# A change to a kernel

A Trainium2 kernel in raw Bass. Each change is traced through the code before it is run; then its result is given, and at the end why.

## The inputs

From the reference program:

~~~python
D_MODEL = 1024
BATCH = 1
SEQ = 128
DEPTH = 2
DEC_BATCH = 1
DEC_SEQ = 512
PAST_LEN = 128
GRID_W = 64
N_HEADS = 8
HEAD_DIM = 64
W_ATT = N_HEADS * HEAD_DIM
NA_ROWS = 8
NA_COLS = 16
NA_SPAN = 2 * NA_COLS
ROPE_BASE = 10000.0
Q_BLOCK = 128
W_CONV = 512
CONV_K = 31
W_POOL = 512
POOL_WINDOWS = (2, 4, 8, 16)
POOL_GROUP = W_POOL // len(POOL_WINDOWS)
W_SGU = 512
SGU_GROUPS = 4
SGU_GROUP_W = W_SGU // SGU_GROUPS
SGU_CHUNK = 128
N_BRANCH = 4
BRANCH_W = 512
N_EXPERTS = 16
EC_CAPACITY = 2
D_EXPERT = 1024
EPS = 1e-6
NEG_INF = -1e30
IN_SIZES = (W_ATT, W_ATT, W_ATT, 2 * W_CONV, W_POOL, W_SGU, W_SGU, N_BRANCH * D_MODEL)
D_IN = sum(IN_SIZES)
IN_SPLITS = tuple(int(s) for s in np.cumsum(IN_SIZES)[:-1])
kernel_name = "hybrid_diffusion_parallel_mixer_step"
_drawn_inputs = setup_inputs
def setup_inputs(seed: int = 0) -> dict:
    key = jax.random.key(seed)
    ks = iter(jax.random.split(key, 40))
    nrm = lambda shape, s: jax.random.normal(next(ks), shape, jnp.float32) * s
    D = D_MODEL
    return {
        'x_prompt': nrm((BATCH, SEQ, D), 1.0),
        'x_sample': nrm((DEC_BATCH, DEC_SEQ, D), 1.0),
        'cache_k': nrm((DEC_BATCH, DEPTH, N_HEADS, PAST_LEN, HEAD_DIM), 1.0),
        'cache_v': nrm((DEC_BATCH, DEPTH, N_HEADS, PAST_LEN, HEAD_DIM), 1.0),
        'c': nrm((DEC_BATCH, D), 1.0),
        'c_ctx': nrm((D,), 1.0),
        'w_ada': nrm((DEPTH, D, 6 * D), 0.5 * D ** -0.5),
        'b_ada': nrm((DEPTH, 6 * D), 0.02),
        'norm1_g': 1.0 + nrm((DEPTH, D), 0.02),
        'w_in': nrm((DEPTH, D, D_IN), D ** -0.5),
        'rpb': nrm((DEPTH, N_HEADS, 2 * NA_ROWS - 1, 2 * NA_COLS - 1), 0.1),
        'conv_w': nrm((DEPTH, CONV_K, W_CONV), CONV_K ** -0.5),
        'conv_b': nrm((DEPTH, W_CONV), 0.02),
        'conv_ln_g': 1.0 + nrm((DEPTH, W_CONV), 0.02),
        'conv_ln_b': nrm((DEPTH, W_CONV), 0.02),
        'pool_w': nrm((DEPTH, len(POOL_WINDOWS), POOL_GROUP, POOL_GROUP), POOL_GROUP ** -0.5),
        'pool_scale': 1.0 + nrm((DEPTH, W_POOL), 0.02),
        'sgu_ln_g': 1.0 + nrm((DEPTH, W_SGU), 0.02),
        'sgu_ln_b': nrm((DEPTH, W_SGU), 0.02),
        'sgu_w': nrm((DEPTH, SGU_GROUPS, SGU_CHUNK, SGU_CHUNK), SGU_CHUNK ** -0.5),
        'sgu_b': 1.0 + nrm((DEPTH, SGU_GROUPS, SGU_CHUNK), 0.02),
        'w_branch': nrm((DEPTH, N_BRANCH, BRANCH_W, D), BRANCH_W ** -0.5),
        'w_out': nrm((DEPTH, D, D), D ** -0.5),
        'norm2_g': 1.0 + nrm((DEPTH, D), 0.02),
        'w_router': nrm((DEPTH, D, N_EXPERTS), D ** -0.5),
        'w1': nrm((DEPTH, N_EXPERTS, D, D_EXPERT), D ** -0.5),
        'w3': nrm((DEPTH, N_EXPERTS, D, D_EXPERT), D ** -0.5),
        'w2': nrm((DEPTH, N_EXPERTS, D_EXPERT, D), D_EXPERT ** -0.5),
        'final_g': 1.0 + nrm((D,), 0.02),
    }
def setup_inputs(seed=0):
    import zlib
    import numpy as np
    out = dict(_drawn_inputs(seed))
    spreads = {}
    factors = {'cache_k': 3.915,
     'cache_v': 3.288,
     'norm1_g': 2.902,
     'rpb': 8.0,
     'conv_b': 7.116,
     'conv_ln_g': 8.0,
     'conv_ln_b': 21.395,
     'pool_scale': 8.0,
     'sgu_ln_g': 8.0,
     'sgu_ln_b': 8.0,
     'sgu_b': 8.0,
     'norm2_g': 6.863,
     'final_g': 7.448}
    for name, (base, spread) in spreads.items():
        noise = np.random.default_rng([zlib.crc32(name.encode()), seed]).standard_normal(out[name].shape)
        drawn = base * np.exp(spread * noise) if base else spread * noise
        out[name] = __import__('jax').numpy.asarray(drawn.astype(out[name].dtype))
    for name, factor in factors.items():
        out[name] = (out[name] * factor).astype(out[name].dtype)
    return out
~~~

## The kernel

This version passes the check below. Parts that the changes do not touch are left out, as marked.

~~~python
from contextlib import ExitStack
import numpy as np
import concourse.bass as bass
from concourse import mybir
F32 = mybir.dt.float32
U32 = mybir.dt.uint32
ALU = mybir.AluOpType
ACT = mybir.ActivationFunctionType
AX = mybir.AxisListType.X
P = 128
LAYERS = 2
D = 1024
KC = D // P
LAT, CTX = 512, 128
TOK = LAT + CTX
HALF = TOK // 2
TT = TOK // P
HEADS, HD = 8, 64
PAIRS = HEADS // 2
GRID_W, ROWS, COLS = 64, LAT // 64, 16
BW = 512
BC = BW // P
# ... lines 23 to 29 left out
NE = 16
CAPL, CAPC = 2 * LAT // NE, 2 * CTX // NE
CAP = CAPL + CAPC
HALVES = 2 * NE
EPS = 1e-6
NEG = -1e30
SLOTS = 3
# ... lines 37 to 53 left out
TILE_AT = [{_t: _n for _n, _t in enumerate(_tiles)} for _tiles in TILES]
# ... lines 55 to 64 left out
EXP_BLOCKS = 6
FIRST_BLOCKS, LOOP_BLOCKS, LAST_BLOCKS = 4, 3 * (HALVES - 2), 2
STAGES = 4
MIX_AT, EXP_AT, _at = [], [], 0
for _l in range(LAYERS):
    MIX_AT.append(_at)
    _at += len(MIX_ORDER[_l]) + (len(NEXT_ADA) if _l == 0 else 0)
    EXP_AT.append(_at)
    _at += EXP_BLOCKS * NE
BLOCK_AT = [{_b: MIX_AT[_l] + _n for _n, _b in enumerate(MIX_ORDER[_l])} for _l in range(LAYERS)]
for _n, _b in enumerate(NEXT_ADA):
    BLOCK_AT[1][_b] = EXP_AT[0] - len(NEXT_ADA) + _n
def tile_count(phase, m):
    return sum(name != "ada" for name, _ in TILES[0][:TILE_AT[0][phase, m] + 1])
def staged_before(l, n):
# ... lines 80 to 85 stand in the diff
SQ_AT, ADD_AT, NORM_AT = {}, {}, {}
_sq = _add = _norm = 0
# ... lines 88 to 94 stand in the diff
PER_LAYER = dict(
    x_stored=16, x_back=16, params_in=16, cache_in=32, ffn_zeroed=32, pads_zero=1,
    tile_done=33, conv_sig=8, conv_in=8, pool_in=8, u_ready=4, zv_ready=5, q_in=8, k_in=8, v_in=8,
    conv_summed=1, conv_mean=1, conv_centred=8, conv_var=1, conv_norm=6, conv_ready=4,
    pool_d=4, poolw_done=4, pool_ready=8, sgu_norm=5, sgu_mixed=4, sgu_ready=4, turned=8, roped=8,
    v_turned=5, v_tok=5, prob_pad=1, bias_built=24,
    s_done=20, s_ready=40, p_exp=40, p_norm=40, p_turned=40, pt_ready=40, o_done=20, o_ready=8,
    gate_done=32, gate_sig=64, br_done=32, br_used=32, out_done=8, x_mixed=16,
# ... lines 103 to 109 stand in the diff
        out[name] = at
        at += n
    return out, at
PAR, NPAR = _layout([("b_ada", 48), ("g1", KC), ("g2", KC), ("conv_b", BC), ("conv_g", BC),
                     ("conv_beta", BC), ("pool_scale", BC), ("conv_w", BC * TAPS), ("router", KC * NE),
                     ("pool_w", BW), ("sgu_w", BW), ("sgu_g", BW), ("sgu_beta", BW), ("sgu_b", BW)])
CON, NCON = _layout([("cos", LAT), ("sin", LAT), ("ident", P), ("ones", P), ("perm", P),
# ... lines 117 to 121 left out
def step_kernel(nc, a):
    with ExitStack() as ctx:
        def sb(name, n):
            return ctx.enter_context(nc.sbuf_tensor(name, [P, n], F32))
        def sem(name):
            return ctx.enter_context(nc.semaphore(name))
        ring = sb("ring", SLOTS * 4096)
# ... lines 129 to 131 left out
        region_b = sb("region_b", 3 * BC * TOK + BC * 656)
        region_r = sb("region_r", 7168)
# ... lines 134 to 136 left out
        sig = sb("sig", 2 * TOK)
        rstd = sb("rstd", 656)
# ... lines 139 to 142 left out
        PS = [ctx.enter_context(nc.psum_tensor(f"ps{i}", [P, 2, 512], F32)) for i in range(4)]
# ... lines 144 to 149 left out
        ones, ident, perm = con("ones", P), con("ident", P), con("perm", P)
        cosT, sinT = con("cos", LAT), con("sin", LAT)
        mod3 = mod[:, :].rearrange("p (c g) -> p c g", g=2)
        msc = mscale[:, :].rearrange("p (n k g) -> p n k g", n=2, g=2)
        sq2 = sq[:, :].rearrange("p (b t) -> p b t", b=2)
# ... lines 155 to 183 left out
        gv = region_x[:, 2560:5120].rearrange("p (t c) -> p t c", t=TT)
        mixed = region_x[:, 1920:2560]
        nmax, rsum, rinv = small[:, 0:2], small[:, 2:4], small[:, 4:6]
        stats6 = small[:, 8:38].rearrange("p (t s) -> p t s", t=TT)
        stats2 = small[:, 38:48].rearrange("p (t s) -> p t s", t=TT)
        vroot = small[:, 48:53]
        merged = region_x[:, :].rearrange("p (k t) -> p k t", k=KC)
        h_tok = region_x[:, :].rearrange("p (t d) -> p t d", t=TT)
        ffn_tok = h_tok
        xs_half = [region_b[0:CAP, b * 512:(b + 1) * 512] for b in range(2)]
        xs_first, xs_rows = region_b[0:CAP, 0:D], region_r[0:CAP, 640:640 + D]
        y_tok = region_b[0:CAP, D:2 * D]
        affT = region_r[0:NE, 1664:2304]
        stage = [region_b[:, 2048:6144], region_b[:, 6144:10240], hT[:, 0:4096], region_x[:, 0:4096]]
        xs = region_r[:, 0:KC * CAP].rearrange("p (k c) -> p k c", k=KC)
        HC = 4 * CAP
        sil = [region_r[:, 3200 + b * HC:3200 + (b + 1) * HC] for b in range(2)]
        xs_next = region_r[:, 3840:3840 + KC * CAP]
        act = region_r[:, 4608:4608 + KC * CAP].rearrange("p (f c) -> p f c", f=KC)
        yT = region_r[:, 5632:5632 + HC].rearrange("p (k c) -> p k c", k=4)
        logit_row = region_r[:, 2560:3200].rearrange("p (b t) -> p b t", b=2)
        affW = region_r[0:NE, 640:1280]
        best = region_r[0:NE, 1280:1280 + CAP]
        best_at = region_r[0:NE, 1408:1408 + CAP]
        aff = rstd[:, 0:80].rearrange("p (t e) -> p t e", t=TT)
        best_raw = region_r[0:NE, 1536:1536 + CAP].bitcast(U32)
# ... lines 210 to 221 stand in the diff
            squared square_used norm_sum var_ready root_ready xr_ready h_ready hc_ready ada_rows ada_row_in ada_turned ada_part_in ada_half mod_sum mod_ready
            tile_done conv_sig conv_in pool_in u_ready zv_ready q_in k_in v_in
            pads_zero conv_summed conv_mean conv_centred conv_var conv_norm conv_ready
            pool_d poolw_done pool_ready sgu_norm sgu_mixed sgu_ready turned roped
            v_turned v_tok prob_pad bias_built
            s_done s_ready p_exp p_norm p_turned pt_ready o_done o_ready
            gate_done gate_sig br_done br_used out_done x_mixed
# ... lines 229 to 235 stand in the diff
            n = {}
            def inc(ins, name=own, by=1):
                n[name] = n.get(name, 0) + by
                ins.then_inc(S[name], by)
                return n[name]
            def link(ins, name=own):
                eng.wait_ge(S[name], inc(ins, name))
            return link, inc
        def needs(eng, l):
            def need(name, n):
                eng.wait_ge(S[name], l * PER_LAYER[name] + n)
            return need
        @block.sync
        def _(sp):
            def load(n, src):
                s = n % SLOTS
                sp.wait_ge(slot_used[s], first_in_slot(n) + 1)
                sp.dma_start(ring[:, s * 4096:(s + 1) * 4096], src).then_inc(slot_loaded[s], 16)
            sp.dma_start(region_m[:, :], a["x0"]).then_inc(start_in, 16)
# ... lines 255 to 263 stand in the diff
                        return a["w_first"][l, n]
                    n -= FIRST_BLOCKS
                    return a["w_exp"][l, n // 3, n % 3] if n < LOOP_BLOCKS else a["w_last"][l, n - LOOP_BLOCKS]
                def load_stage(n):
                    if n >= SLOTS + STAGES:
                        before = EXP_AT[l] + n - STAGES
                        sp.wait_ge(slot_loaded[before % SLOTS], 16 * (first_in_slot(before) + 1))
                    at = (n - SLOTS) % STAGES
                    sp.dma_start(stage[at], expert_block(n)).then_inc(stage_in[at], 16)
# ... lines 273 to 275 left out
                load_stage(SLOTS)
                load_stage(SLOTS + 1)
                if l == 0:
                    for n, b in enumerate(NEXT_ADA):
                        load(BLOCK_AT[1][b], a["w_ada"][n])
                for n in range(SLOTS):
                    load(EXP_AT[l] + n, expert_block(n))
                need("h2_turned", TT)
                load_stage(SLOTS + 2)
# ... lines 285 to 290 stand in the diff
            sp.wait_ge(stored, 16 * KC)
            sp.wait_ge(kv_stored, 2 * 16 * LAYERS)
        @block.tensor
        def _(pe):
# ... lines 295 to 300 left out
            def weights(n, turns=0):
                s = n % SLOTS
                pe.wait_ge(slot_loaded[s], 16 * (first_in_slot(n) + 1 + turns))
                return ring[:, s * 4096:(s + 1) * 4096].rearrange("p (k n) -> p k n", k=KC)
            def read(n):
                pending.append(n % SLOTS)
            def columns(split):
                return ((0, 0, HALF), (1, HALF, TOK)) if split == "half" else ((0, 0, LAT), (1, LAT, TOK))
            def over_partitions(ps, total, ranges, done):
                for b, t0, t1 in ranges:
# ... lines 311 to 318 stand in the diff
            def layer(l):
                need = needs(pe, l)
                block_at = BLOCK_AT[l]
                tile = [0]
                def evacuated(name, m):
# ... lines 324 to 326 left out
                    signal, each = {"pool": ("pool_in", 2), "u": ("u_ready", 1), "v": ("zv_ready", 1), "q": ("q_in", 2),
                                    "k": ("k_in", 2), "val": ("v_in", 2)}[name]
                    return signal, each * (m + 1)
# ... lines 330 to 339 left out
                def project(w, m, split):
# ... lines 341 to 403 left out
                pe.wait_ge(S["square_used"], ADD_AT["conv", l] + BC - 1)
# ... lines 405 to 458 left out
                def scores(u):
# ... lines 460 to 467 left out
                    rows = [slice(hb * HD, (hb + 1) * HD) for hb in range(2)]
# ... lines 469 to 489 left out
                def weigh_values(u):
# ... lines 491 to 497 left out
                    for i, (_, n, src) in enumerate(chunks):
                        for hb in range(2):
                            rows, cols = slice(hb * HD, (hb + 1) * HD), slice((2 * m + hb) * HD, (2 * m + hb + 1) * HD)
# ... lines 501 to 521 left out
                for o, n in enumerate(GATE_ORDER):
                    base = block_at["gate", 2 * n]
                    split = "group" if n == 1 else "half"
# ... lines 525 to 611 left out
                last.then_inc(S["logit_turned"], 1)
# ... lines 613 to 626 left out
                pe.transpose(PS[3][0:CAP, 0, NE:2 * NE], best_at, ident[0:NE, 0:NE]).then_inc(S["best_turned"], 1)
# ... lines 628 to 634 left out
                def turn_rows(g, b=0):
                    if type(g) is int and g < 2:
                        pe.wait_ge(rows_in[0], l * (8 * NE) + 16)
# ... lines 638 to 643 left out
                def turn_y(j):
# ... lines 645 to 649 left out
                    last.then_inc(S["y_turned"], 1)
                def expert_block(n, turns, ps, moving, done):
                    w = weights(EXP_AT[l] + n, turns)
                    for m in range(4):
                        for k in range(KC):
                            for at in range(0, P, WCOLS):
                                z = (m, k, at) == (3, KC - 1, P - WCOLS)
                                ins = (pe.matmul if z else mm)(
                                    ps[at:at + WCOLS, m * CAP:(m + 1) * CAP],
# ... lines 659 to 661 left out
                    read(EXP_AT[l] + n)
                def expert_half(i, n, turns, second):
# ... lines 664 to 667 left out
                    if type(i) is not int or i:
                        need("xs_parked", i)
                    turn_rows(i + 2)
                    if type(i) is not int or i:
                        need("b_used", i)
                    expert_block(n + 1, turns, b_ps, xs, "b_done")
                    if second:
                        turn_y(i - 3)
                        need("act_ready", i - 1)
                        expert_block(n + 2, turns, y_ps, act, "y_done")
                turn_rows(0, 0)
                turn_rows(1, 1)
                expert_half(0, 0, 0, False)
# ... lines 681 to 701 stand in the diff
            for l in range(LAYERS):
                layer(l)
        @block.scalar
        def _(sc):
            sc.dma_start(cond[:, :], a["cond"]).then_inc(cond_in, 16)
            sc.dma_start(consts[:, :], a["consts"]).then_inc(start_in, 16)
            sc.wait_ge(cond_in, 16)
# ... lines 709 to 717 stand in the diff
                sc.activation(ap, ap, ACT.Sqrt).then_inc(S["root_ready"], 1)
            def modulate(l, norm):
                at = KC * NORM_AT["mix" if norm else "in", l]
                sc.wait_ge(S["mod_ready"], 2 * l + norm + 1)
                for k in range(KC):
                    sc.wait_ge(S["xr_ready"], at + k + 1)
                    sc.activation(h[:, k, 0:LAT], h[:, k, 0:LAT], ACT.Identity, scale=msc[:, norm, k, 0:1],
                                  bias=mod3[:, 24 * norm + k, 0:1]).then_inc(S["h_ready"], 1)
# ... lines 726 to 734 left out
            def layer(l):
# ... lines 736 to 768 left out
                for c in range(BC):
# ... lines 770 to 772 left out
                    for b, t0, t1 in ((0, 0, LAT), (1, LAT, TOK)):
                        sc.activation(sig2[:, c % 2, t0:t1], ps[:, b, 0:t1 - t0], ACT.Sigmoid).then_inc(S["conv_sig"], 1)
# ... lines 775 to 803 left out
                sc.activation(rstd[:, 0:CLEN], rstd[:, 0:CLEN], ACT.Sqrt).then_inc(S["root_ready"], 1)
                def pool_out(g):
                    need("poolw_done", g + 1)
                    for b, t0, t1 in ((0, 0, LAT), (1, LAT, TOK)):
                        sc.activation(br_pool[:, g, t0:t1], PS[3][:, b, 0:t1 - t0], ACT.Copy,
                                      scale=par("pool_scale", BC)[:, g:g + 1]).then_inc(S["pool_ready"], 1)
                def by_group(phase, m, dst, ctx_dst, scale, name):
                    ps = tile_of(phase, m)
                    sc.activation(group_major(dst), in_rows(ps[:, 0, :]), ACT.Copy, scale=scale).then_inc(S[name], 1)
# ... lines 813 to 815 left out
                for m in range(PAIRS):
                    by_group("q", m, qs[:, m, 0:LAT], qs[:, m, LAT:TOK], HD ** -0.5, "q_in")
                    if m == 1:
                        root(3 * l + 2, vroot)
                        for c in range(BC):
                            need("conv_norm", 2 + c + 1)
                            sc.activation(br_conv[:, c, 0:CLEN], br_conv[:, c, 0:CLEN], ACT.Silu,
                                          scale=par("conv_g", BC)[:, c:c + 1],
                                          bias=par("conv_beta", BC)[:, c:c + 1]).then_inc(S["conv_ready"], 1)
# ... lines 825 to 837 left out
                def copy_turned(u, hb):
# ... lines 839 to 842 left out
                    if hb == 0:
                        sc.activation(sig[:, TOK:TOK + n * P], PS[2][:, 1, 0:n * P], ACT.Copy).then_inc(S["pt_ready"], 1)
# ... lines 845 to 891 left out
                sc.activation(logit_row, PS[3][:, :, 0:HALF], ACT.Copy).then_inc(S["logit_rows"], 1)
# ... lines 893 to 898 left out
                sc.activation(affT[:, 0:LAT], PS[2][0:NE, 0, :], ACT.Copy).then_inc(S["aff_copied"], 1)
                sc.activation(affT[:, LAT:TOK], PS[2][0:NE, 1, 0:CTX], ACT.Copy).then_inc(S["aff_copied"], 1)
                def h_rows_out(t):
# ... lines 902 to 905 left out
                    sc.dma_start(a["h_tok"][t * P:(t + 1) * P, :], h_tok[:, t, :]).then_inc(S["h2_stored"], 16)
# ... lines 907 to 916 left out
                h_rows_out(4)
                if l + 1 < LAYERS:
# ... lines 919 to 929 stand in the diff
                sc.sem_inc(S["y_scaled"], 2)
                for i in range(HALVES):
# ... lines 932 to 937 left out
                    n = (blocks_of(i)[2] or 0) + SLOTS
                    if SLOTS < n < EXP_BLOCKS * NE:
                        at, slot = (n - SLOTS) % STAGES, (EXP_AT[l] + n) % SLOTS
                        sc.wait_ge(stage_in[at], 16 * (staged_before(l, n) + 1))
                        sc.wait_ge(slot_used[slot], first_in_slot(EXP_AT[l] + n) + 1)
                        sc.activation(ring[:, slot * 4096:(slot + 1) * 4096], stage[at], ACT.Copy)\
# ... lines 944 to 956 stand in the diff
                layer(l)
        @block.vector
        def _(v):
            link, inc = linker(v, "dve_step")
            def add_square(key, k, n):
                v.wait_ge(S["squared"], SQ_AT[key] + k + 1)
# ... lines 963 to 969 stand in the diff
            def normalise(key, roots):
                inverse_root(key, roots)
                for k in range(KC):
                    v.tensor_tensor(h[:, k, :], x[:, k, :], rstd[:, 0:TOK], ALU.mult).then_inc(S["xr_ready"], 1)
            def modulation(l, norm, g, raw):
                n0, n1 = (0, 4 * ADA_EARLY[l]) if norm == 0 else (4 * ADA_EARLY[l], 48)
                v.wait_ge(S["mod_sum"], ADA_BLOCKS * l + n1 // 4)
                link(v.tensor_tensor(mod3[:, n0:n1, :], raw[:, n0:n1, :],
                                     par("b_ada", 48)[:, n0:n1].unsqueeze(2).broadcast_to([P, n1 - n0, 2]), ALU.add))
                link(v.scalar_tensor_tensor(msc[:, norm], mod3[:, 24 * norm + 8:24 * norm + 16, :], 1.0,
                                            par(g, KC).unsqueeze(2).broadcast_to([P, KC, 2]), ALU.add, ALU.mult),
                     "mod_ready")
            def layer(l):
                need = needs(v, l)
                if l == 0:
                    for k in range(1, KC):
                        add_square(("in", 0), k, TOK)
                    normalise(("in", 0), 1)
                    need("params_in", 16)
                    modulation(0, 0, "g1", mod3)
                need("pads_zero", 1)
                def conv_input(c):
                    need("conv_sig", 2 * (c + 1))
                    tile = (f"conv{c // 2}", 2 * (c % 2) + 1)
# ... lines 994 to 997 left out
                    v.tensor_tensor(yp[:, 2 * CPAD + LAT:2 * CPAD + TOK], ps[:, 1, 0:CTX], sig2[:, c % 2, LAT:TOK],
                                    ALU.mult).then_inc(S["conv_in"], 1)
# ... lines 1000 to 1013 left out
                for c in range(BC):
                    for b, t0, t1 in ((0, 0, LAT), (1, CCTX, CLEN)):
                        v.scalar_tensor_tensor(br_conv[:, c, t0:t1], PS[3][:, b, 0:t1 - t0], -1.0 / BW,
                                               br_conv[:, c, t0:t1], ALU.mult, ALU.add).then_inc(S["conv_centred"], 1)
# ... lines 1018 to 1081 left out
                def normed(u, hb):
# ... lines 1083 to 1085 left out
                    v.tensor_scalar(prob[:, hb, lo:448], prob[:, hb, lo:448], rinv[:, hb:hb + 1], None,
                                    ALU.mult).then_inc(S["p_norm"], 1)
# ... lines 1088 to 1109 left out
                for o, n in enumerate(GATE_ORDER):
                    for m in range(KC):
# ... lines 1112 to 1116 left out
                        dst = merged[:, m, :] if o == 0 else gate
# ... lines 1118 to 1134 left out
                for m in range(KC):
# ... lines 1136 to 1138 left out
                    if m >= 2:
                        add_square(("mix", l), m - 1, TOK)
                add_square(("mix", l), KC - 1, TOK)
                normalise(("mix", l), 4 * l + 4)
                need("logit_turned", 1)
                v.wait_ge(S["xr_ready"], KC * NORM_AT["mix", l] + KC)
                by_grp = PS[2][:, :, :].rearrange("p b n -> p (b n)")[:, 0:TOK]\
                    .rearrange("p (t g s) -> p t s g", t=TT, g=4)[:, :, 0:NE, :]
                link(v.tensor_reduce(aff, by_grp, AX, ALU.add))
                link(v.tensor_reduce(rt_max, aff, AX, ALU.max))
                link(v.tensor_tensor(aff, aff, rt_max.unsqueeze(2).broadcast_to([P, TT, NE]), ALU.subtract), "logit_sub")
                need("aff_exp", 1)
                link(v.tensor_reduce(rt_sum, aff, AX, ALU.add))
                link(v.reciprocal(rt_sum, rt_sum))
                link(v.tensor_tensor(aff, aff, rt_sum.unsqueeze(2).broadcast_to([P, TT, NE]), ALU.mult), "aff_ready")
                need("aff_copied", 2)
                link(v.tensor_copy(affW, affT))
                for c0, t0, t1, cap in ((0, 0, LAT, CAPL), (CAPL, LAT, TOK, CAPC)):
                    for c in range(c0, c0 + cap, 8):
                        link(v.max(best[:, c:c + 8], affW[:, t0:t1]))
                        link(v.max_index(best_raw[:, c:c + 8], best[:, c:c + 8], affW[:, t0:t1]))
                        if c + 8 < c0 + cap:
                            link(v.match_replace(affW[:, t0:t1], best[:, c:c + 8], affW[:, t0:t1], -1.0))
                link(v.tensor_copy(best_at[:, 0:CAPL], best_raw[:, 0:CAPL]))
                link(v.tensor_scalar(best_at[:, CAPL:CAP], best_raw[:, CAPL:CAP], float(LAT), None, ALU.add), "best_found")
                need("best_turned", 1)
                for half in range(2):
# ... lines 1166 to 1171 stand in the diff
                    need("y_done", j + 1)
                    need("y_turned", j + 1)
                    v.tensor_copy(flat(yT), PS[1][:, 0, 0:HC]).then_inc(S["y_copied"], 1)
                def to_ring(m):
                    n = m + SLOTS
                    if n >= EXP_BLOCKS * NE:
                        return
                    at, slot = (n - SLOTS) % STAGES, (EXP_AT[l] + n) % SLOTS
                    v.wait_ge(stage_in[at], 16 * (staged_before(l, n) + 1))
                    v.wait_ge(slot_used[slot], first_in_slot(EXP_AT[l] + n) + 1)
                    v.tensor_copy(ring[:, slot * 4096:(slot + 1) * 4096], stage[at]).then_inc(slot_loaded[slot], 16)
                v.sem_inc(S["y_copied"], 1)
# ... lines 1184 to 1186 left out
                for i in range(HALVES):
                    e, half = divmod(i, 2)
                    need("rows_turned", i + 3)
# ... lines 1190 to 1195 stand in the diff
                        inc(v.tensor_tensor(sil[0], PS[0][:, 1, 0:HC], sil[0], ALU.mult), "b_used")
                    elif e < NE - 1:
                        need("xs_parked", i + 1)
                        v.tensor_copy(flat(xs), xs_next).then_inc(S["xs_ready"], 2)
                    to_ring(w3)
                    if e:
                        copy_y(i - 2)
# ... lines 1203 to 1221 stand in the diff
            for l in range(LAYERS):
                layer(l)
            inverse_root(("in", LAYERS), 4 * LAYERS + 1)
            for k in range(KC):
                v.scalar_tensor_tensor(h[:, k, :], x[:, k, :], con("final_g", KC)[:, k:k + 1], rstd[:, 0:TOK],
                                       ALU.mult, ALU.mult).then_inc(out_ready, 1)
        @block.gpsimd
        def _(g):
            g.wait_ge(start_in, 16 * 2)
            link, inc = linker(g, "pool_step")
            def ada_sum(l, n, raw):
                g.wait_ge(S["ada_part_in"], ADA_BLOCKS * l + n + 1)
                link(g.tensor_tensor(ada_part[:, :, 0:2, :], ada_part[:, :, 0:2, :], ada_part[:, :, 2:4, :], ALU.add),
                     "ada_half")
                g.tensor_tensor(raw[:, 4 * n:4 * n + 4, :], ada_part[:, :, 0, :], ada_part[:, :, 1, :],
                                ALU.add).then_inc(S["mod_sum"], 1)
            def modulate_context(l, norm):
                at = KC * NORM_AT["mix" if norm else "in", l]
                g.wait_ge(S["mod_ready"], 2 * l + norm + 1)
                for k in range(KC):
                    g.wait_ge(S["xr_ready"], at + k + 1)
                    g.tensor_scalar(h[:, k, LAT:TOK], h[:, k, LAT:TOK], msc[:, norm, k, 1:2],
                                    mod3[:, 24 * norm + k, 1:2], ALU.mult, ALU.add).then_inc(S["hc_ready"], 1)
# ... lines 1245 to 1253 stand in the diff
                first = ADA_EARLY[l] + 2
                early = sums.index(ADA_EARLY[l])
                for n in sums[:early]:
                    ada_sum(l, n, mod3)
                modulate_context(l, 0)
                for n in sums[early:sums.index(first)]:
                    ada_sum(l, n, mod3)
                for c in range(BC):
                    w = 2 << c
                    if c == 1:
                        ada_sum(l, first, mod3)
# ... lines 1265 to 1267 left out
                    for d in range(c + 1):
                        dst = (psum_a, psum_b)[d % 2]
                        width -= 1 << d
                        link(g.tensor_tensor(dst[:, 0:width], src[:, 0:width], src[:, 1 << d:(1 << d) + width], ALU.add))
                        src = dst
                    off = PPAD - w // 2
                    edge = con("edge", 64)[:, c * 16:(c + 1) * 16]
                    for t0, n in ((0, LAT), (PCTX - PPAD, CTX)):
                        for e, at in enumerate((off + t0, off + t0 + n - 8)):
                            link(g.tensor_tensor(src[:, at:at + 8], src[:, at:at + 8], edge[:, e * 8:(e + 1) * 8], ALU.mult))
# ... lines 1278 to 1286 left out
                for head in range(HEADS):
# ... lines 1288 to 1293 left out
                    for var in range(3):
                        at = WIDE // 3 - 8 * var
                        g.tensor_tensor(
                            bias_m[:, head % 2, var, :].rearrange("p (g r j) -> p g r j", g=4, r=ROWS),
                            bias_w[:, :, at:at + 32].rearrange("p r (g j) -> p g r j", g=4),
                            mask[:, var, :].rearrange("p (g j) -> p g j", g=4).unsqueeze(2).broadcast_to([P, 4, ROWS, 8]),
                            ALU.add).then_inc(S["bias_built"], 1)
# ... lines 1301 to 1308 left out
                need("h2_stored", 16 * TT)
# ... lines 1310 to 1316 left out
                def split_rows(n):
                    e = min(n, HALVES - 1) // 2
                    g.wait_ge(rows_in[e % 2], l * (8 * NE) + 16 * (e // 2 + 1))
                    need("rows_turned", n if n > 2 else 1)
# ... lines 1321 to 1327 stand in the diff
                                                 out_offset=bass.IndirectOffsetOnAxis(ap=slot_row[:, e:e + 1], axis=0))\
                                .then_inc(rows_added[0], 16)
                        return
                    need("y_scaled", j + 3)
                    g.indirect_dma_start(out=a["ffn_rows"], in_=y_tok[:, half * 512:(half + 1) * 512], in_offset=None,
                                         compute_op=ALU.add,
                                         out_offset=bass.IndirectOffsetOnAxis(ap=slot_half[:, j:j + 1], axis=0))\
                        .then_inc(rows_added[half], 16)
# ... lines 1336 to 1338 left out
                for i in range(HALVES):
                    n = i + 3
                    if n < HALVES + 2:
                        split_rows(n)
                        if n % 2 and n // 2 + 1 < NE:
# ... lines 1344 to 1351 stand in the diff
    return min(max(cb * COLS - COLS // 2, 0), GRID_W - 2 * COLS)
def attention_units():
# ... lines 1354 to 1362 left out
def _constants():
    half, nf = HD // 2, HD // 4
    inv = (1.0 / (10000.0 ** (np.arange(nf) / nf))).astype(np.float32)
    tok = np.arange(LAT).reshape(ROWS, 8, 8).transpose(1, 0, 2).reshape(-1)
    out = np.zeros((P, NCON), np.float32)
    cos, sin = np.zeros((HD, LAT), np.float32), np.zeros((HD, LAT), np.float32)
    perm = np.zeros((P, P), np.float32)
    for part, pos in ((0, tok // GRID_W), (1, tok % GRID_W)):
        ang = (pos[:, None].astype(np.float32) * inv[None, :]).astype(np.float32)
        for s in range(2):
            rows = slice(part * half + s * nf, part * half + (s + 1) * nf)
            cos[rows] = np.cos(ang).T
            sin[rows] = np.sin(ang).T * (1 if s else -1)
# ... lines 1376 to 1380 left out
    for var, cb in enumerate((0, 1, 3)):
        col = cb * COLS + qcol
        start = np.clip(col - COLS // 2, 0, GRID_W - COLS)
        key = span_start(cb) + np.arange(32)
# ... lines 1385 to 1405 left out
def kernel(**inputs):
# ... lines 1407 to 1409 left out
    L = LAYERS
    tokens = np.concatenate([i["x_sample"][0], i["x_prompt"][0]], 0)
    w_in = i["w_in"]
    conv = w_in[:, :, 1536:2560].reshape(L, D, 2, BC, P)[:, :, ::-1].transpose(0, 1, 3, 2, 4).reshape(L, D, 1024)
# ... lines 1414 to 1432 left out
    w_exp = w_exp[:, 2:HALVES]
    params = np.zeros((L, P, NPAR), np.float32)
    row = lambda v: np.broadcast_to(v.reshape(L, 1, -1), (L, P, v[0].size))
    for name, value in (
# ... lines 1437 to 1439 left out
            ("conv_w", i["conv_w"].reshape(L, TAPS, BC, P).transpose(0, 3, 2, 1).reshape(L, P, -1)),
            ("router", i["w_router"].reshape(L, KC, P, NE).transpose(0, 2, 1, 3).reshape(L, P, -1)),
# ... lines 1442 to 1447 left out
    wide = np.zeros((L, HEADS, 15, 31 + 2 * 24), np.float32)
    wide[..., 24:55] = i["rpb"]
    q = np.arange(P)
    qrow, qcol = (q // 8) % 8, (q // 64) * 8 + q % 8
    at_row = np.arange(ROWS)[None, :] - qrow[:, None] + 7
    at_col = np.arange(WIDE)[None, :] - 16 - qcol[:, None] + 15 + 24
    bias = wide[:, :, at_row[:, :, None], at_col[:, None, :]]
    arrays = {
        "x0": tokens.T.reshape(KC, P, TOK).transpose(1, 0, 2).reshape(P, -1),
        "cond": np.concatenate([np.stack([i["c"][0], i["c_ctx"]], -1).reshape(KC, P, 2).transpose(1, 0, 2)
# ... lines 1458 to 1463 stand in the diff
    arrays = {k: np.ascontiguousarray(v) for k, v in arrays.items()}
    nc = bacc.Bacc("TRN2", target_bir_lowering=False, num_devices=1)
    a = {k: nc.dram_tensor(f"in_{k}", v.shape, F32, kind="ExternalInput").ap() for k, v in arrays.items()}
    a["x_store"] = nc.dram_tensor("x_store", (P, KC * TOK), F32, kind="Internal").ap()
    a["h_rows"] = nc.dram_tensor("h_rows", (2 * TOK, D // 2), F32, kind="Internal").ap()
    a["h_tok"] = a["h_rows"].rearrange("(t b) d -> t (b d)", b=2)
    a["ffn_rows"] = nc.dram_tensor("ffn_rows", (2 * TOK, D // 2), F32, kind="Internal").ap()
    a["ffn_tok"] = a["ffn_rows"].rearrange("(t b) d -> t (b d)", b=2)
    a["ffn"] = a["ffn_rows"].rearrange("(t p b) d -> p t (b d)", p=P, b=2)
    for name, shape in (("y", (P, KC, TOK)), ("new_k", (L, P, PAIRS, CTX)), ("new_v", (L, CTX, BW))):
        a[name] = nc.dram_tensor(f"out_{name}", shape, F32, kind="ExternalOutput").ap()
# ... lines 1475 to 1479 left out
    return (np.ascontiguousarray(y[LAT:][None]), np.ascontiguousarray(y[:LAT][None]),
            np.ascontiguousarray(new_k), np.ascontiguousarray(new_v))
~~~

## The check

Each version is built for the chip and then run in the instruction-level simulator with its race detector on. The run must end, and the outputs must be finite and agree with the reference within bounds. A version can fail by a data race, a semaphore race, a deadlock, NaN or inf, wrong values, a read of memory that it has not written, or a refusal by the build. The simulator fills memory that was never written with NaN and refuses most reads of bytes that still belong to an earlier tile.

## Change 1, to the kernel above

~~~diff
--- before.py
+++ after.py
@@ -80,6 +80,7 @@
     return l * -(-(EXP_BLOCKS * NE - SLOTS - (n - SLOTS) % STAGES) // STAGES) + (n - SLOTS) // STAGES
 def blocks_of(i):
     return [2 * i, 2 * i + 1, None] if i < 2 else [FIRST_BLOCKS + 3 * (i - 2) + b for b in range(3)]
+TAIL = [("A", k) for k in range(4)] + [("B", k) for k in range(4)] + [("AB", k) for k in range(4, KC)]
 def first_in_slot(n):
     return n // SLOTS
 SQUARES = [("in", 0), ("conv", 0), ("mix", 0), ("in", 1), ("conv", 1), ("mix", 1), ("in", 2)]
@@ -88,7 +89,7 @@
 for _key in SQUARES:
     SQ_AT[_key], ADD_AT[_key] = _sq, _add
     _sq += BC if _key[0] == "conv" else KC
-    _add += (BC if _key[0] == "conv" else KC) - 1
+    _add += 3 if _key[0] == "conv" or _key[0] == "in" and _key[1] else KC - 1
     if _key[0] != "conv":
         NORM_AT[_key] = _norm
         _norm += 1
@@ -103,7 +104,7 @@
     logits=1, logit_rows=1, logit_turned=1, logit_sub=1, aff_exp=1, aff_ready=1, aff_turned=1, aff_copied=2,
     best_found=1, best_turned=1, slot_ready=1, h2_turned=5, h2_tok=5, h2_stored=80,
     rows_turned=34, rows_split=32, xs_parked=32, xs_ready=32, a_done=32, b_done=32, b_used=32, sil_ready=32, act_ready=32,
-    y_done=32, y_copied=33, y_turned=33, y_scaled=34, ffn_in0=16, ffn_in1=16, ffn_turned=8, ffn_added=16)
+    y_done=32, y_copied=33, y_turned=33, y_scaled=34, ffn_in0=16, ffn_in1=16, ffn_turned=12, ffn_added=24, half_added=3)
 def _layout(parts):
     at, out = 0, {}
     for name, n in parts:
@@ -210,12 +211,16 @@
         slot_gate = rstd[0:CAP, 80:80 + NE]
         slot_half = rstd[0:CAP, 112:112 + 2 * NE].bitcast(U32)
         slot_row = rstd[0:CAP, 144:144 + NE].bitcast(U32)
+        last_at = rstd[0:CAP, 160:161]
+        token_no, place = region_r[0:CAP, 2560:3200], region_r[0:CAP, 1664:2304]
+        half_sum = sig[:, TOK:2 * TOK]
         rt_max, rt_sum = small[:, 56:61], small[:, 61:66]
         slot_loaded = [sem(f"slot_loaded{i}") for i in range(SLOTS)]
         slot_used = [sem(f"slot_used{i}") for i in range(SLOTS)]
         stage_in = [sem(f"stage_in{i}") for i in range(STAGES)]
         start_in, cond_in, cond_ready = sem("start_in"), sem("cond_in"), sem("cond_ready")
         stored, kv_stored, bias_in = sem("stored"), sem("kv_stored"), sem("bias_in")
+        place_in, place_ready = sem("place_in"), sem("place_ready")
         rows_in, rows_added = [sem("rows_in0"), sem("rows_in1")], [sem("rows_added0"), sem("rows_added1")]
         out_ready = sem("out_ready")
         names = """x_stored x_back params_in cache_in ffn_zeroed dve_step pool_step
@@ -229,7 +234,7 @@
             logits logit_rows logit_turned logit_sub aff_exp aff_ready aff_turned aff_copied
             best_found best_turned slot_ready h2_turned h2_tok h2_stored
             rows_turned rows_split xs_parked xs_ready a_done b_done b_used sil_ready act_ready
-            y_done y_copied y_turned y_scaled ffn_in0 ffn_in1 ffn_turned ffn_added""".split()
+            y_done y_copied y_turned y_scaled ffn_in0 ffn_in1 ffn_turned ffn_added half_added""".split()
         S = {n: sem(n) for n in names}
         block = ctx.enter_context(nc.Block())
         def linker(eng, own):
@@ -255,9 +260,6 @@
             for slot in range(SLOTS):
                 sp.sem_inc(slot_used[slot], 1)
             for l in range(LAYERS):
-                if l:
-                    for half in range(2):
-                        sp.wait_ge(S[f"ffn_in{half}"], 16 * l)
                 need = needs(sp, l)
                 def expert_block(n):
                     if n < FIRST_BLOCKS:
@@ -285,6 +287,12 @@
                 need("h2_stored", 16 * TT)
                 for n in range(SLOTS + 3, EXP_BLOCKS * NE):
                     load_stage(n)
+                last = EXP_AT[l] + EXP_BLOCKS * NE - 2
+                sp.wait_ge(slot_loaded[last % SLOTS], 16 * (first_in_slot(last) + 1))
+                for half, each in enumerate((16 * (NE - 1), 16)):
+                    sp.wait_ge(rows_added[half], (l + 1) * each)
+                    sp.dma_start(ffn_tok[:, :, half * 512:(half + 1) * 512], a["ffn"][:, :, half * 512:(half + 1) * 512])\
+                        .then_inc(S[f"ffn_in{half}"], 16)
             for k in range(KC):
                 sp.wait_ge(out_ready, k + 1)
                 sp.dma_start(a["y"][:, k, :], h[:, k, :]).then_inc(stored, 16)
@@ -311,8 +319,17 @@
                     last = (pe.matmul if b else mm)(ps[:, b, 0:t1 - t0], ones, total[:, t0:t1], start=True, stop=True)
                 last.then_inc(done, 1)
             def norm_sum(key):
-                pe.wait_ge(S["square_used"], ADD_AT[key] + KC - 1)
-                over_partitions(PS[2], rstd, columns("half"), S["norm_sum"])
+                if key[0] == "mix" or key[1] == 0:
+                    pe.wait_ge(S["square_used"], ADD_AT[key] + KC - 1)
+                    over_partitions(PS[2], rstd, columns("half"), S["norm_sum"])
+                    return
+                pe.wait_ge(S["half_added"], 3 * key[1])
+                for b, t0, t1 in columns("half"):
+                    pe.matmul(PS[1][:, b, 0:t1 - t0], ones, rstd[:, t0:t1], start=True, stop=False)
+                pe.wait_ge(S["square_used"], ADD_AT[key] + 3)
+                for b, t0, t1 in columns("half"):
+                    last = pe.matmul(PS[1][:, b, 0:t1 - t0], ones, half_sum[:, t0:t1], start=False, stop=True)
+                last.then_inc(S["norm_sum"], 1)
             def h_chunk(where, l, k):
                 pe.wait_ge(S["h_ready"], KC * NORM_AT[where, l] + k + 1)
                 pe.wait_ge(S["hc_ready"], KC * NORM_AT[where, l] + k + 1)
@@ -681,21 +698,38 @@
                 expert_half(1, 2, 0, False)
                 with pe.Fori(2, HALVES) as i:
                     expert_half(i, FIRST_BLOCKS, i - 2, True)
+                def tail(step):
+                    kind, k = TAIL[step]
+                    ps = PS[step % 2 * 2]
+                    if step >= 2:
+                        need("ffn_added", 2 * (step - 1))
+                    elif step:
+                        need("xs_parked", HALVES)
+                    else:
+                        need("b_used", HALVES)
+                    if "B" in kind:
+                        need("y_scaled", HALVES + 1 + k // 4)
+                        chunk = y_tok[:, k * P:(k + 1) * P]
+                        pe.wait_ge(place_ready, l + 1)
+                        for b, t0, t1 in columns("group"):
+                            last = pe.matmul(ps[:, b, 0:t1 - t0], chunk, place[:, t0:t1], start=True, stop=kind == "B")
+                    if "A" in kind:
+                        need(f"ffn_in{k // 4}", 16)
+                        for t in range(TT):
+                            out, rows = ps[:, t // 4, (t % 4) * P:(t % 4 + 1) * P], ffn_tok[:, t, k * P:(k + 1) * P]
+                            last = pe.transpose(out, rows, ident) if kind == "A" else \
+                                pe.matmul(out, rows, ident, start=False, stop=t >= 3)
+                    last.then_inc(S["ffn_turned"], 1)
                 for b in range(LAST_BLOCKS):
+                    if b:
+                        for step in range(4):
+                            tail(step)
                     turn_y(HALVES - 3 + b)
                     need("act_ready", HALVES)
                     expert_block(FIRST_BLOCKS + LOOP_BLOCKS + b, 0, y_ps, act, "y_done")
                 turn_y(HALVES - 1)
-                need("xs_parked", HALVES)
-                for k in range(KC):
-                    if k % 4 == 0:
-                        need(f"ffn_in{k // 4}", 16)
-                    if k >= 2:
-                        need("ffn_added", 2 * (k - 1))
-                    for t in range(TT):
-                        last = pe.transpose(PS[k % 2][:, t // 4, (t % 4) * P:(t % 4 + 1) * P],
-                                            ffn_tok[:, t, k * P:(k + 1) * P], ident)
-                    last.then_inc(S["ffn_turned"], 1)
+                for step in range(4, len(TAIL)):
+                    tail(step)
                 assert not pending
                 norm_sum(("in", l + 1))
             pe.wait_ge(cond_ready, 1)
@@ -709,9 +743,12 @@
             sc.activation(cond[:, :], cond[:, :], ACT.Silu).then_inc(cond_ready, 1)
             sc.wait_ge(start_in, 16 * 2)
             def square(key, k, src, n):
-                if k >= 3:
-                    sc.wait_ge(S["square_used"], ADD_AT[key] + k - 2)
-                dst = sq2[:, k % 2, 0:n] if k else rstd[:, 0:n]
+                halves = key[0] == "in" and key[1]
+                if halves and k in (3, 5):
+                    sc.wait_ge(S["half_added"], 3 * (key[1] - 1) + (1 if k == 3 else 3))
+                elif k >= 7 if halves else k >= 3:
+                    sc.wait_ge(S["square_used"], ADD_AT[key] + (1 if halves else k - 2))
+                dst = half_sum[:, 0:n] if halves and k == 4 else sq2[:, k % 2, 0:n] if k else rstd[:, 0:n]
                 sc.activation(dst, src, ACT.Square).then_inc(S["squared"], 1)
             def root(var, ap):
                 sc.wait_ge(S["var_ready"], var)
@@ -919,11 +956,15 @@
                     for n in range(4, ADA_EARLY[1]):
                         ada_rows_in(l + 1, n, PS[1], ada_row_next)
                         ada_parts_in(l + 1, n, PS[1])
+                need("logit_turned", 1)
+                sc.dma_start(token_no, a["token_no"]).then_inc(place_in, 16)
                 def scale_y(j):
                     e, half = divmod(j, 2)
                     need("y_turned", j + 2)
-                    if e:
-                        sc.wait_ge(rows_added[0], l * (16 * NE) + 16 * e)
+                    if (e, half) == (NE - 1, 1):
+                        sc.wait_ge(rows_added[1], 16 * (l + 1))
+                    elif e:
+                        sc.wait_ge(rows_added[0], l * (16 * (NE - 1)) + 16 * e)
                     sc.activation(y_tok[:, half * 512:(half + 1) * 512], PS[3][0:CAP, 0, :], ACT.Copy,
                                   scale=slot_gate[:, e:e + 1]).then_inc(S["y_scaled"], 1)
                 need("slot_ready", 1)
@@ -944,13 +985,9 @@
                             .then_inc(slot_loaded[slot], 16)
                 for j in range(HALVES - 3, HALVES):
                     scale_y(j)
-                need("h2_stored", 16 * TT)
-                for half, each in enumerate((16 * NE, 16)):
-                    sc.wait_ge(rows_added[half], (l + 1) * each)
-                    sc.dma_start(ffn_tok[:, :, half * 512:(half + 1) * 512], a["ffn"][:, :, half * 512:(half + 1) * 512])\
-                        .then_inc(S[f"ffn_in{half}"], 16)
+                need("y_scaled", HALVES + 2)
                 for k in range(KC):
-                    need("ffn_added", 2 * (k + 1))
+                    need("ffn_added", 2 * (k + 5))
                     square(("in", l + 1), k, x[:, k, :], TOK)
                 root(3 * l + 4, rstd[:, 0:TOK])
             for l in range(LAYERS):
@@ -963,7 +1000,8 @@
                 link(v.tensor_tensor(rstd[:, 0:n], rstd[:, 0:n], sq2[:, k % 2, 0:n], ALU.add), "square_used")
             def inverse_root(key, roots):
                 v.wait_ge(S["norm_sum"], NORM_AT[key] + 1)
-                inc(v.tensor_scalar(rstd[:, 0:TOK].rearrange("p (b t) -> p b t", b=2), PS[2][:, :, 0:HALF],
+                ps = PS[1] if key[0] == "in" and key[1] else PS[2]
+                inc(v.tensor_scalar(rstd[:, 0:TOK].rearrange("p (b t) -> p b t", b=2), ps[:, :, 0:HALF],
                                     1.0 / D, EPS, ALU.mult, ALU.add), "var_ready")
                 v.wait_ge(S["root_ready"], roots)
                 link(v.reciprocal(rstd[:, 0:TOK], rstd[:, 0:TOK]))
@@ -1166,6 +1204,7 @@
                     link(v.tensor_scalar(slot_half.rearrange("p (e b) -> p e b", b=2)[:, :, half],
                                          PS[3][0:CAP, 0, NE:2 * NE], 2.0, float(half), ALU.mult, ALU.add))
                 link(v.tensor_copy(slot_row, PS[3][0:CAP, 0, NE:2 * NE]))
+                v.tensor_copy(last_at, PS[3][0:CAP, 0, 2 * NE - 1:2 * NE])
                 link(v.tensor_copy(slot_gate, PS[3][0:CAP, 0, 0:NE]), "slot_ready")
                 flat = lambda t: t.rearrange("p k c -> p (k c)")
                 def copy_y(j):
@@ -1190,6 +1229,9 @@
                     v.tensor_copy(xs_next[:, half * HC:(half + 1) * HC], PS[2][:, 0, 0:HC]).then_inc(S["xs_parked"], 1)
                     w1, w3, w2 = blocks_of(i)
                     to_ring(w1)
+                    if i == 3:
+                        v.wait_ge(place_in, 16 * (l + 1))
+                        v.tensor_scalar(place, token_no, last_at, None, ALU.is_equal).then_inc(place_ready, 1)
                     need("b_done", i + 1)
                     need("sil_ready", i + 1)
                     if half == 0:
@@ -1203,19 +1245,23 @@
                     if half:
                         link(v.tensor_tensor(flat(act)[:, HC:2 * HC], PS[0][:, 1, 0:HC], sil[1], ALU.mult), "b_used")
                         v.tensor_copy(flat(act)[:, 0:HC], sil[0]).then_inc(S["act_ready"], 2)
-                for j in range(HALVES - 2, HALVES):
-                    copy_y(j)
-                for k in range(KC):
-                    need("ffn_turned", k + 1)
+                copy_y(HALVES - 2)
+                def add_later_square(k):
+                    v.wait_ge(S["squared"], SQ_AT["in", l + 1] + k + 1)
+                    link(v.tensor_tensor(half_sum, half_sum, sq2[:, k % 2, 0:TOK], ALU.add), "square_used")
+                for step, (kind, k) in enumerate(TAIL):
+                    need("ffn_turned", step + 1)
                     for g, (b, t0, t1) in enumerate(((0, 0, LAT), (1, LAT, TOK))):
-                        link(v.scalar_tensor_tensor(x[:, k, t0:t1], PS[k % 2][:, b, 0:t1 - t0], mod3[:, 40 + k, g:g + 1],
-                                                    x[:, k, t0:t1], ALU.mult, ALU.add), "ffn_added")
-                    if k >= 2:
-                        add_square(("in", l + 1), k - 1, TOK)
+                        link(v.scalar_tensor_tensor(x[:, k, t0:t1], PS[step % 2 * 2][:, b, 0:t1 - t0],
+                                                    mod3[:, 40 + k, g:g + 1], x[:, k, t0:t1], ALU.mult, ALU.add), "ffn_added")
+                    if step == 3:
+                        copy_y(HALVES - 1)
+                    if k >= 6:
+                        add_later_square(k - 1)
                 if l + 1 < LAYERS:
                     v.wait_ge(S["params_in"], 16 * (l + 2))
                     modulation(l + 1, 0, "g1", mod_next)
-                add_square(("in", l + 1), KC - 1, TOK)
+                add_later_square(KC - 1)
                 if l + 1 < LAYERS:
                     normalise(("in", l + 1), 4 * l + 5)
             v.wait_ge(start_in, 16 * 2)
@@ -1245,9 +1291,7 @@
             def layer(l):
                 need = needs(g, l)
                 if l:
-                    g.wait_ge(S["y_turned"], l * PER_LAYER["y_turned"])
-                    for half, each in enumerate((16 * NE, 16)):
-                        g.wait_ge(rows_added[half], l * each)
+                    g.wait_ge(S["ffn_turned"], l * PER_LAYER["ffn_turned"])
                 link(g.memset(ypad, 0.0))
                 g.memset(zp, 0.0).then_inc(S["pads_zero"], 1)
                 sums = list(range(0 if l == 0 else ADA_EARLY[l], ADA_BLOCKS))
@@ -1321,7 +1365,7 @@
                     g.tensor_copy(xs_half[0], xs_rows[:, n % 2 * 512:(n % 2 + 1) * 512]).then_inc(S["rows_split"], 1)
                 def add_rows(j):
                     e, half = divmod(j, 2)
-                    if e < NE - 1:
+                    if e < NE - 2:
                         if half:
                             need("y_scaled", j + 3)
                             g.indirect_dma_start(out=a["ffn_tok"], in_=y_tok, in_offset=None, compute_op=ALU.add,
@@ -1344,8 +1388,10 @@
                             fetch_rows(n // 2 + 1)
                     if i >= 3:
                         add_rows(i - 3)
-                for j in range(HALVES - 3, HALVES):
-                    add_rows(j)
+                add_rows(HALVES - 3)
+                for k in range(1, 4):
+                    g.wait_ge(S["squared"], SQ_AT["in", l + 1] + k + 1)
+                    link(g.tensor_tensor(rstd[:, 0:TOK], rstd[:, 0:TOK], sq2[:, k % 2, 0:TOK], ALU.add), "half_added")
             for l in range(LAYERS):
                 layer(l)
 def span_start(cb):
@@ -1458,6 +1504,7 @@
                                 .reshape(P, -1), np.zeros((P, 30), np.float32)], 1),
         "consts": consts, "params": params, "bias": bias,
         "w_mix0": w_mix[0], "w_mix1": w_mix[1], "w_ada": w_ada, "w_exp": w_exp, "w_first": w_first, "w_last": w_last,
+        "token_no": np.broadcast_to(np.arange(TOK, dtype=np.float32), (CAP, TOK)),
         "ck": i["cache_k"][0].reshape(L, PAIRS, 2, P, HD).transpose(0, 2, 4, 1, 3).reshape(L, P, PAIRS, P),
         "cv": i["cache_v"][0].transpose(0, 2, 1, 3).reshape(L, P, BW),
     }
~~~

### Trace

1. Hunks in order.
 - `TAIL`: 12 steps, A k0-3, B k0-3, AB k4-7.
 - `_add` becomes 3 for ("in",1) and ("in",2).
 - `PER_LAYER`: ffn_turned=12, ffn_added=24, half_added=3.
 - New views: `last_at` rstd col 160, `token_no` region_r 2560:3200, `place` 1664:2304, `half_sum` sig 640:1280. Semaphores place_in, place_ready and half_added are added.
 - SP: the ffn_in wait at layer start is removed; both ffn loads move here.
 - PE: split `norm_sum` in PS[1]; `tail` in PS[0]/PS[2].
 - ScalarE: square waits, token_no DMA, `scale_y` waits.
 - VectorE: PS[1] read, last_at, place, tail adds.
 - GpSimd: layer-start wait, fewer scatters, three square adds.
 - Host: token_no array.

2. Overlaps of the views. CAP=80. xs is 0:640, xs_rows 640:1664, sil 3200:3840, xs_next 3840:4480, act 4608:5248, yT 5632:5952. place lies on affT, whose reader `link(v.tensor_copy(affW, affT))` is earlier on VectorE. token_no lies on logit_row, and `need("logit_turned", 1)` precedes its DMA. last_at sits after slot_row (144:160). Whether the unprinted `ada_row_next` touches sig or region_r is not shown.

3. Does `place` read settled bytes? VectorE waits `place_in` 16(l+1) at i=3. The last_at copy has no wait of its own, but the linked slot_gate copy follows it, and the Trainium skill (TensorE page) states that the VectorE queue is strict FIFO; that later completion and several further waits separate the copy from its use. best_at for context slots carries +512, so the values run 0..639 and match arange(640). Column 2*NE-1 = 31 is expert 15. All 80 partitions are written by the DMA. Closed.

4. Scatter counts. e=0..13 make one full-row add each (14), and j=28 adds one more on rows_added[0]: 15*16=240 per layer. j=29 gives rows_added[1] 16. SP waits exactly these. `scale_y(30)` waits l*240+240, so half 0 of y_tok is free; `scale_y(31)` waits rows_added[1]. The wait for 224 at e=14 cannot be met early, since j=28 is issued only after y_scaled 31, itself behind that 224. GpSimd's loop issues up to j=28, and `add_rows(HALVES - 3)` is 29. Closed.

5. Is region_x free when SP loads ffn_tok? stage[3] is region_x 0:4096. Blocks n with (n-3)%4=3 end at n=94, since 91%4=3, and `last` is EXP_AT+94. Its slot_loaded increment comes from the VectorE copy out of the stage. n=95 uses stage 0. h_tok storage is covered by SP's h2_stored wait. Closed.

6. Does the tail deadlock? PE at b=0 does turn_y(29) and block 94, giving y_done 31. Tail 0 waits b_used 32, then ffn_in0. That load needs scatter j=28 (y_scaled 31, from turn_y(28), done in trip i=31), so it can complete. VectorE runs copy_y(30) on y_done 31 and y_turned 31 (turns -1..29), then adds steps 0-3. PE steps 2 and 3 need ffn_added 2 and 4, available. Then turn_y(30), block 95, VectorE copy_y(31) on y_done 32, turn_y(31), tail 4. Nothing before copy_y(31) waits on tail 4. The SP wait on rows_added[1] needs only y_scaled 32 from turn_y(29). Closed.

7. PSUM in the tail. Steps alternate PS[0], PS[2]; step s waits 2(s-1), which is step s-2's two adds. Step 1 waits xs_parked 32, the last reader of PS[2] from rows. B steps contract 80 partitions of y_tok with place: k0-3 need y_scaled 33 (j=30), k4-7 need 34 (j=31). AB starts each bank with place, columns 0:512 and 512:640, `stop=False`, then adds rows.T by identity with start=False, t=0..3 in bank 0 and t=4 in bank 1. Does a later start clear bits within a bank? None is issued until both are read. stop=True only on t=3 and t=4; the Trainium skill (PSUM page) says last_mm has no observable effect. x[k] gets ffn plus expert 15 exactly once.

8. Squares. ScalarE needs ffn_added 2(k+5): chunk k finishes at step k+4, so it fits. Destinations: k0 rstd, k1 sq2[1], k2 sq2[0], k3 sq2[1] after half_added +1, k4 half_sum, k5 sq2[1] after +3, k6 sq2[0] after k2 was added, k7 sq2[1] after square_used +1 (k5). GpSimd adds 1,2,3; VectorE adds 5,6 in the steps with k=6,7, then 7: three, equal to `_add`. half_added totals 3 and 6, as PE waits. The conditional in `elif` parses as two branches as intended. Each GpSimd add is linked, so successive adds wait.

9. Does square 0 overwrite live rstd columns? slot_gate was read by ScalarE itself with y_scaled 34 waited; slot_row and slot_half scatters ended by rows_added; last_at was read before place_ready, which PE passed before step 4. Closed.

10. `norm_sum` in PS[1]: copy_y(31) read bank 0 before the step-4 add, which PE needs for step 6. VectorE's `inverse_root` picks PS[1] for the same keys. The next layer's matmuls on h follow h_ready. Where layer 1's remaining ada blocks write is left out.

11. Removed waits. GpSimd now waits ffn_turned 12: the last step read y_tok, place and ffn_tok, and it follows ffn_in1 and so all scatters. SP's removed ffn_in wait: its next loads go to ring slots under slot_used. Does anything zero ffn_rows before the ffn read lands? The issuer of ffn_zeroed is not printed. GpSimd (ffn_turned) and ScalarE (ffn_added) are ordered behind the read; only an SP issue would be exposed. This stays an unseen line.

12. Slot release: the four tails stand between `read` of block 94 and the next turn_y. Deferral of that slot_used blocks only the next layer's loads, and SP then waits on nothing circular, since the ffn loads do not need it. Closed.

13. Weighing: counters, banks and one-hot arithmetic agree on the printed lines. The riskiest new access is SP's early ffn load over stage[3], closed by the `slot_loaded[last % SLOTS]` wait. Remaining doubt lies in unprinted aliases and the removed SP wait. The forecast is that the version passes.

Verdict before the run: it passes the check (chance of passing: 77 in 100).

### Result

The version passed the check. It also gave the right result on a Trainium2 chip.

## Why change 1 passed

A near version failed with a data race:

~~~text
PsumBankConflict: PSUM bank conflict (core 0): DVE READ(ps2) and the earlier PE WRITE(ps2) both use PSUM bank 4, partitions 0-31, and nothing orders them: the earlier instruction is PE instruction #8513 and engine DVE is only synchronized with PE instructions through #8512.
Prior Instruction I-3814 :  PE Matmult wait:S[half_added]>=3 out=[dt.float32@ps2_set:[[1024, 128], [1, 320]]] in=[dt.float32@rstd_set:[[656, 128], [1, 320]], dt.float32@consts_set+1152:[[1576, 128], [1, 128]]] start_tensor_calc=True stop_tensor_calc=False tile_size=(128, 128) tile_position=(0, 0) 
[cut]
~~~

From that version to this one:

~~~diff
--- before.py
+++ after.py
@@ -326,8 +326,8 @@
                 pe.wait_ge(S["half_added"], 3 * key[1])
                 for b, t0, t1 in columns("half"):
-                    pe.matmul(PS[2][:, b, 0:t1 - t0], ones, rstd[:, t0:t1], start=True, stop=False)
+                    pe.matmul(PS[1][:, b, 0:t1 - t0], ones, rstd[:, t0:t1], start=True, stop=False)
                 pe.wait_ge(S["square_used"], ADD_AT[key] + 3)
                 for b, t0, t1 in columns("half"):
-                    last = pe.matmul(PS[2][:, b, 0:t1 - t0], ones, half_sum[:, t0:t1], start=False, stop=True)
+                    last = pe.matmul(PS[1][:, b, 0:t1 - t0], ones, half_sum[:, t0:t1], start=False, stop=True)
                 last.then_inc(S["norm_sum"], 1)
             def h_chunk(where, l, k):
@@ -1001,5 +1001,6 @@
             def inverse_root(key, roots):
                 v.wait_ge(S["norm_sum"], NORM_AT[key] + 1)
-                inc(v.tensor_scalar(rstd[:, 0:TOK].rearrange("p (b t) -> p b t", b=2), PS[2][:, :, 0:HALF],
+                ps = PS[1] if key[0] == "in" and key[1] else PS[2]
+                inc(v.tensor_scalar(rstd[:, 0:TOK].rearrange("p (b t) -> p b t", b=2), ps[:, :, 0:HALF],
                                     1.0 / D, EPS, ALU.mult, ALU.add), "var_ready")
                 v.wait_ge(S["root_ready"], roots)
~~~

The easiest place to break is the early half of `norm_sum`. For `("in", 1)`, PE waits only `half_added` 3 and then writes ones × rstd. `half_added` 3 follows `squared` for k=3, which needs `ffn_added` 16, so it covers tail steps 0 to 7 only. Steps 9 and 11 also fill `PS[step % 2 * 2]`, which is `PS[2]`. Step 9's reads are ordered by PE's own wait for `ffn_added` 20 in step 11; VectorE's reads of step 11 come later, and nothing puts them before the matmul.

The near version aimed this matmul at `PS[2]`. The message shows it: PE #8513, `wait:S[half_added]>=3`, out ps2, bank 4, with DVE synchronised only through #8512. The DVE read is likely the first add of tail step 11, whose producer would be #8512; the message does not name that instruction. Rule, from the message and the PSUM page: two engines on one bank and quadrant must be ordered.

Here the matmul writes `PS[1]`, which the tail never uses. Its last reader is `copy_y(HALVES - 1)`, on `PS[1][:, 0, 0:HC]`, placed before step 4's adds. Tail step 6 waits `ffn_added` 10, and `half_added` 3 lies behind 16. `inverse_root` reads `PS[1]` for the same keys after `norm_sum`. The second group of matmuls waits `square_used` +3, which follows all tail adds, so only the early group was exposed.

The trace in hindsight. The forecast was right. Step 10 decided it: `copy_y(31)` precedes the step-4 adds, PE needs those for step 6, and writer and reader choose `PS[1]` for the same keys. It did not show why `PS[2]` would fail: `half_added` 3 covers `ffn_added` 16 of 24, PE's wait in step 11 reaches 20, and step 11's two adds stay uncovered. Steps 2, 10 and 11 left doubts on left-out lines: `ada_row_next`, the next layer's ada blocks, and the issuer of `ffn_zeroed`. The clean check and the right chip result show no fault from these, though the simulator alone settles nothing about the chip.

To carry over. When a reduction is split so that its first matmul starts on an earlier semaphore, compare that count with the last pending read of the target PSUM bank, and check that the consumer reads the bank chosen for the same keys.
